# A change to a kernel

A Trainium2 kernel in Tile. Each change is traced through the code before it is run; then its result is given, and at the end why.

## The inputs

From the reference program:

~~~python
D_MODEL = 2048
BATCH = 1
SEQ = 256
DEPTH = 1
MIX_WIDTH = D_MODEL
POOL_WIDTH = MIX_WIDTH // 2
POOL_WINDOWS = (2, 4, 8, 16)
POOL_GROUP = POOL_WIDTH // len(POOL_WINDOWS)
ATTN_WIDTH = MIX_WIDTH - POOL_WIDTH
HEAD_DIM = 128
N_HEADS = ATTN_WIDTH // HEAD_DIM
DILATED_PATTERNS = ((128, 1), (512, 4), (2048, 16))
MAX_WINDOW = max(w for w, _ in DILATED_PATTERNS)
Q_BLOCK = 128
IN_WIDTH = POOL_WIDTH + 3 * ATTN_WIDTH
D_FF = 4 * D_MODEL
NORM_EPS = 1e-6
N_BRANCH = 4
BRANCH_WIDTH = 512
EPS = 1e-6
N_MOD = 6
DA_HEADS = 4
DA_QK_DIM = 64
DA_V_DIM = 128
N_BUCKETS = 32
MAX_DISTANCE = 128
ML_HEADS = 4
ML_DIM = 128
ML_CONV = 4
GLA_HEADS = 4
GLA_DK = 64
GLA_DV = 128
GLA_RANK = 16
GLA_TAU = 16.0
CHUNK = 64
S5_CH = 16
S5_GROUPS = BRANCH_WIDTH // S5_CH
S5_STATE = 64
FFN_HIDDEN = -(-(8 * D_MODEL) // (3 * 256)) * 256
DA_QK_W = DA_HEADS * 2 * DA_QK_DIM
DA_V_W = DA_HEADS * DA_V_DIM
ML_W = ML_HEADS * ML_DIM
GLA_K_W = GLA_HEADS * GLA_DK
GLA_V_W = GLA_HEADS * GLA_DV
def setup_inputs(seed=0):
    out = dict(first_inputs(seed))
    for name, value in second_inputs(seed + 1).items():
        if name != "x":
            out[name + "_2"] = value
    return out
def setup_inputs(seed=0):
    import zlib
    import numpy as np
    out = dict(_drawn_inputs(seed))
    spreads = {}
    factors = {'ada_b_2': 3.315,
     'norm_g_2': 7.569,
     'gla_ba_2': 6.012,
     's5_a_re_2': 64.0,
     's5_a_im_2': 64.0,
     's5_log_dt_2': 64.0,
     's5_b_re_2': 64.0,
     's5_b_im_2': 64.0,
     's5_c_re_2': 64.0,
     's5_c_im_2': 64.0,
     's5_glu_b_2': 64.0,
     'b_gate_2': 36.443,
     'rel_bias_2': 7.784}
    for name, (base, spread) in spreads.items():
        noise = np.random.default_rng([zlib.crc32(name.encode()), seed]).standard_normal(out[name].shape)
        drawn = base * np.exp(spread * noise) if base else spread * noise
        out[name] = __import__('jax').numpy.asarray(drawn.astype(out[name].dtype))
    for name, factor in factors.items():
        out[name] = (out[name] * factor).astype(out[name].dtype)
    return out
~~~

## The kernel

This version passes the check below. Parts that the changes do not touch are left out, as marked.

~~~python
import math
from collections import deque
import numpy as np
import concourse.bass as bass
import concourse.tile as tile
from concourse import mybir
F32 = mybir.dt.float32
F32R = mybir.dt.float32r
U8 = mybir.dt.uint8
AF = mybir.ActivationFunctionType
ALU = mybir.AluOpType
AX = mybir.AxisListType
PSUM = bass.MemoryType.PSUM
# ... lines 14 to 19 stand in the diff
IN_ORDER = (("h", 0), ("u", 6), ("u", 7), ("h", 1), ("h", 2), ("u", 4), ("u", 5), ("h", 3), ("h", 4),
            ("u", 2), ("u", 3), ("h", 5), ("h", 6), ("h", 7), ("u", 0), ("u", 1))
BB = 16
LIMIT = 4.5
BIG = 1.0e30
MAGIC = 12582912.0
_COLS = {}
_n = 0
for _name, _w in (
    ("g_mix", 16), ("pool_scale", 8), ("pool_g", 8), ("attn_g", 8), ("g_mlp", 16), ("g_fin", 16),
# ... lines 30 to 41 left out
def build(tc, I, out, dbg=None, stop=None):
    nc = tc.nc
    V, S, G, E = nc.vector, nc.scalar, nc.gpsimd, nc.tensor
    dbg = dbg or {}
    queued = {"V": 0.0, "A": 0.0}
# ... lines 47 to 51 left out
    def note(e, o, ns):
        queued[e] += (70 if e == "V" else 190) * 1e-3 + free_size(o) * ns * 1e-3
    def act(o, i, f=AF.Identity, scale=1.0, bias=0.0, accum=None):
        if f == AF.Identity and isinstance(bias, float) and bias == 0.0 and isinstance(scale, float):
            f = AF.Copy
        kw = {} if accum is None else {"accum_out": accum}
        S.activation(out=o, in_=i, func=f, scale=scale, bias=bias, **kw)
        note("A", o, 0.833)
    def stt(o, a, s, b, op0, op1, accum=None, eng=None):
        kw = {} if accum is None else {"accum_out": accum}
        (eng or V).scalar_tensor_tensor(out=o, in0=a, scalar=s, in1=b, op0=op0, op1=op1, **kw)
        if eng is None:
            note("V", o, 1.04)
    def tt(o, a, b, op, eng=None):
        (eng or V).tensor_tensor(out=o, in0=a, in1=b, op=op)
        if eng is None:
            note("V", o, 1.04)
    def ts(o, a, s1, op0, s2=None, op1=None, eng=None):
        if op1 is None:
            (eng or V).tensor_scalar(out=o, in0=a, scalar1=s1, scalar2=None, op0=op0)
        else:
            (eng or V).tensor_scalar(out=o, in0=a, scalar1=s1, scalar2=s2, op0=op0, op1=op1)
        if eng is None:
            note("V", o, 0.52)
    MUL, ADD, SUB, MAX, MIN = ALU.mult, ALU.add, ALU.subtract, ALU.max, ALU.min
# ... lines 77 to 79 left out
    base = tc.alloc_tile_pool(name="base", bufs=1, side="left")
    wraw = tc.alloc_tile_pool(name="wraw", bufs=RB, side="left")
    whl = tc.alloc_tile_pool(name="whl", bufs=HB, side="left")
    apool = tc.alloc_tile_pool(name="apool", bufs=16, side="left")
    psum = tc.alloc_tile_pool(name="psum", bufs=1, space=PSUM)
    rstack = []
    def rpool(name, bufs=1):
        p = tc.alloc_tile_pool(name=name, bufs=bufs, side="right", reuse_waits="tile")
        rstack.append(p)
        return p
# ... lines 90 to 93 left out
    def pmm():
        return psum.tile([P, 512], F32, tag="mm", name="mm", bufs=4)
    def psd():
        return psum.tile([P, 512], F32, tag="sd", name="sd", bufs=3)
    def psy():
        return psum.tile([P, 512], F32, tag="sy", name="sy", bufs=1)
    cols = base.tile([P, NCOL], F32, tag="cols", name="cols")
    kc = base.tile([P, NKC], F32, tag="kc", name="kc")
    ones = base.tile([P, 1], F32, tag="ones", name="ones")
    mod = base.tile([P, 96], F32, tag="mod", name="mod")
# ... lines 104 to 108 left out
    def col(name, k=0, n=1):
        c = _COLS[name] + k
        return cols[:, c:c + n]
    def small(tag, w, bufs=2):
        return base.tile([P, w], F32, tag=tag, name=tag, bufs=bufs)
    def sq_tile():
        return base.tile([P, T], F32, tag="sqt", name="sqt", bufs=3)
    def tmp_tile():
        return base.tile([P, T], F32, tag="tmpt", name="tmpt", bufs=3)
    def row_tile(tag):
        return base.tile([P, T], F32, tag=tag, name=tag, bufs=1)
    def atile():
        return apool.tile([P, 512], F32R, tag="A", name="A")
    def split_hi(dst, src, g=None):
        act(dst[:, 0:T], src, scale=1.0 if g is None else g)
    def split_lo(dst, src, g=None):
# ... lines 125 to 128 left out
    def split(dst, src, g=None):
        split_hi(dst, src, g)
        split_lo(dst, src, g)
    class Ssq:
        def __init__(self, tag):
            self.acc = row_tile(tag)
            self.first = True
        def square(self, src, scale=1.0):
            if self.first:
                self.first = False
                act(self.acc, src, AF.Square, scale=scale)
                return lambda: None
            q = sq_tile()
            act(q, src, AF.Square, scale=scale)
            return lambda: tt(self.acc, self.acc, q, ADD)
        def add(self, src, scale=1.0):
            self.square(src, scale)()
    def token_sums(acc, name):
        ps = psd()
        for h in range(2):
            E.matmul(ps[:, h:h + 1], acc[:, h * 128:(h + 1) * 128], ones[:, 0:1], start=True, stop=True)
        return ps
    def rstd(ps, n, w=2, eps=1e-6, tag="rstd"):
        c = small(tag, w)
        ts(c, ps[:, 0:w], 1.0 / n, MUL, eps, ADD)
        act(c, c, AF.Sqrt)
        V.reciprocal(out=c, in_=c)
        return c
    def preload(f):
        act(small("pre", 1), ones, f)
    def bcast(c, dst=None):
        ps = psd()
        for h in range(2):
            E.matmul(ps[:, h * 128:(h + 1) * 128], c[:, h:h + 1].to_broadcast([P, P]), ident, start=True, stop=True)
        if dst is None:
            return ps[:, 0:T]
        act(dst, ps[:, 0:T])
    class Unit:
        def __init__(self, w, nb, mm, fin=None, start=None):
            self.w, self.nb, self.mm, self.fin, self.start = w, nb, mm, fin, start
            self.hi = self.lo = None
            self.urgent = False
    groups = []
    seq = []
    def group(units, phases=None, before=None):
        groups.append((units, phases or [list(range(units[0].nb))], before))
    state = {"dma": 0, "hi": 0, "lo": 0, "done": 0}
    raws = {}
    def issue_dma():
        while state["dma"] < len(seq) and state["dma"] < state["lo"] + RB:
            u = seq[state["dma"]]
            r = wraw.tile([P, 2048], F32, tag="raw", name="raw")
# ... lines 181 to 183 left out
    def pump_hi(most=99):
        while most and state["hi"] < state["dma"] and state["hi"] < state["done"] + HB:
# ... lines 186 to 188 left out
            u.hi = whl.tile([P, 2048], F32R, tag="hi", name="hi")
            act(u.hi[:, 0:w], raws[state["hi"]][:, 0:w])
            state["hi"] += 1
    def pump_lo():
        while state["lo"] < state["hi"]:
# ... lines 194 to 196 left out
            tt(u.lo[:, 0:w], raws.pop(state["lo"])[:, 0:w], u.hi[:, 0:w].bitcast(F32), SUB)
# ... lines 198 to 201 left out
    done = set()
    laters = []
    nexts = []
    def spawn(gen, prio=5):
        clock[1] += 1
        tasks.append([prio, clock[1], gen, 0])
        tasks.sort(key=lambda t: t[:2])
    def slot(force=False):
        clock[0] += 1
        for t in list(tasks):
            if t[3] > clock[0]:
                continue
            if not force and (queued["V"] > LIMIT or queued["A"] > LIMIT):
                break
            try:
                t[3] = clock[0] + (next(t[2]) or 1)
            except StopIteration:
                tasks.remove(t)
    def until(name):
        while name not in done:
            slot(True)
    def drain():
        while tasks:
            slot(True)
    def settle():
        while laters:
            laters.pop(0)()
    def follow():
        now = list(nexts)
        nexts.clear()
        for f in now:
            f()
    def pe_time(us):
        for e in queued:
            queued[e] = max(0.0, queued[e] - us)
    lstack = []
    def run_group(g):
        units, phases, before = g
        if before:
            before()
        for pi, ks in enumerate(phases):
            last = pi == len(phases) - 1
            for u in units:
                if pi == 0 and u.start:
                    u.start(u)
                u.mm(u, ks)
                pe_time(5.25 * len(ks) / 16)
                if last:
                    state["done"] += 1
                    if not u.urgent:
                        pump_hi()
                    follow()
                    if u.fin:
                        u.fin(u)
                    if u.urgent:
                        settle()
                        pump_hi()
                    pump_lo()
# ... lines 260 to 271 stand in the diff
            u.count = 0
        def mm(u, ks):
            for j in ks:
                mm3(u.ps[:, 0:T], u, j, xs[j], u.count == 0, u.count == nb - 1)
                u.count += 1
# ... lines 277 to 282 stand in the diff
            if u.q == 0:
                shared["ps"] = [pmm(), pmm()]
        def mm(u, ks):
            for kk in range(4):
                j = u.q * 4 + kk
                wh = u.hi[:, kk * 512:(kk + 1) * 512]
                wl = u.lo[:, kk * 512:(kk + 1) * 512]
                for t in range(2):
                    xh = xs[j][:, t * 128:(t + 1) * 128]
                    xl = xs[j][:, T + t * 128:T + (t + 1) * 128]
                    ps = shared["ps"][t]
                    E.matmul(ps, xh, wh, start=(j == 0), stop=False)
                    E.matmul(ps, xh, wl, start=False, stop=False)
                    E.matmul(ps, xl, wh, start=False, stop=(j == 15))
        us = []
        for q in range(4):
            u = Unit(ws[q], 16, mm, (lambda u: fin(shared["ps"])) if q == 3 else None, start)
            u.q = q
            us.append(u)
        return us
    wm = I["wm"]
    wi = [0]
    def nextw():
        wi[0] += 1
        return wm[wi[0] - 1]
    env = {}
    X1 = [None] * 16
    XO = [None] * 16
    XM = [None] * 16
    def v_fin(g):
        def fin(pss):
            until("stats")
            for t in range(2):
                act(env["v1"][:, t, g * 512:(g + 1) * 512], pss[t], scale=env["r1c"][:, t:t + 1])
        return fin
    for g in range(2):
        for u in swapped([nextw() for _ in range(4)], X1, v_fin(g)):
            group([u])
    def u_fin(m):
        def fin(ps):
            if m % 2 == 0:
                env["u"] = env["mwork"].tile([P, 2, T], F32, tag="u", name="u", bufs=2)
            tt(env["u"][:, m % 2, :], ps, env["r1b"], MUL)
            if m % 2 == 1:
                spawn(pool_mix(m // 2, env["u"]), 4)
        return fin
    def pool_mix(g, u):
# ... lines 330 to 335 left out
        while step < w:
# ... lines 337 to 346 left out
        ps = psd()
# ... lines 348 to 368 left out
        def fin(ps):
            until("r1b")
            env["q"] = env["awork"].tile([P, T], F32, tag="q", name="q", bufs=2)
            stt(env["q"], ps, 128.0 ** -0.5, env["r1b"], MUL, MUL)
        return fin
    def k_fin(h):
        def fin(ps):
            k = env["awork"].tile([P, T], F32, tag="k", name="k", bufs=2)
            tt(k, ps, env["r1b"], MUL)
            spawn(dil_head(h, env["q"], k), 3)
# ... lines 379 to 381 left out
        ps = psd()
# ... lines 383 to 397 left out
        V.reciprocal(out=dn, in_=dn)
# ... lines 399 to 430 left out
    def wo_unit(m):
        def start(u):
            ps = pmm()
            ps2 = psy() if m == 0 else pmm() if m == 1 else ps
            u.ps = [ps[:, 0:T], ps2[:, T:2 * T]]
            u.n = [0, 0]
        def mm(u, ks):
            for j in ks:
                until(f"pool{j // 2}" if j < 8 else f"head{j - 8}")
                i = j // 8
                mm3(u.ps[i], u, j, XO[j], u.n[i] == 0, u.n[i] == 7)
                u.n[i] += 1
# ... lines 443 to 461 left out
        u.urgent = m >= 14
# ... lines 463 to 468 left out
    us = [wo_unit(m) for m in range(16)]
# ... lines 470 to 472 left out
    FF = [None] * 16
    def up_fin(c, j):
        def fin(ps):
            until("mlp_r")
            z = tmp_tile()
            tt(z, ps, env["r1b"], MUL)
            stt(z, z, 0.0, z, MAX, MUL)
            FF[j] = env["bp"].tile([P, 512], F32R, tag="B", name="B", bufs=BB)
            split_hi(FF[j], z)
            laters.append(lambda: split_lo(FF[j], z))
        return fin
    def down_fin(c, m):
        def fin(ps):
            x = env["x"][:, m, :]
            tt(x, x, ps, ADD)
            if c == 3:
                laters.append(env["ssq_f"].square(x))
                laters.append(env["ssq_g"].square(x, col("g_fin", m)))
        return fin
    LATE = [list(range(14)), [14, 15]]
    for c in range(4):
        us = [dense(nextw(), XM, up_fin(c, j), urgent=j >= 14) for j in range(16)]
        if c == 0:
            group(us[0:2], LATE)
            us = us[2:]
        for u in us:
            group([u])
        us = [dense(nextw(), FF, down_fin(c, m), urgent=c == 3 and m == 15) for m in range(16)]
        group(us[0:2], LATE)
        for u in us[2:]:
            group([u])
    n_block1 = len(groups)
    H = [None] * 16
# ... lines 506 to 508 left out
    def copy_fin(key, tag, scale=1.0, after=None):
        def fin(ps):
            proj[key] = pj(tag)
            act(proj[key], ps, scale=scale)
            if after:
                after()
        return fin
    def silu2_fin(key, tag):
        def fin(ps):
            t = tmp_tile()
            act(t, ps, AF.Tanh, scale=0.5)
            proj[key] = pj(tag)
            stt(proj[key], t, 1.0, ps, ADD, MUL)
        return fin
    def tanh_fin(key, tag, after=None):
        def fin(ps):
            proj[key] = pj(tag)
            act(proj[key], ps, AF.Tanh, scale=0.5)
            if after:
                after()
        return fin
    def conv_fin(key, tag, tile_i, s):
        def fin(ps):
            y = tmp_tile()
            act(y, ps, scale=col("conv", 24 + tile_i))
            proj[key] = pj(tag)
            def taps():
                for j in (2, 1, 0):
                    d = 3 - j
                    stt(y[:, d:T], ps[:, 0:T - d], col("conv", j * 8 + tile_i), y[:, d:T], MUL, ADD)
                nexts.append(silu)
            def silu():
                t = tmp_tile()
                act(t, y, AF.Tanh, scale=0.5)
                ts(y, y, 0.5 * s, MUL)
                stt(proj[key], t, 1.0, y, ADD, MUL)
            laters.append(taps)
        return fin
    def vtok_fin(key, tag, ext=0):
        def fin(pss):
            w = 128 + ext
            v = env["pj"].tile([P, 2, 4, w], F32, tag=tag, name=tag, bufs=1)
            for t in range(2):
                act(v[:, t, :, 0:128], pss[t].rearrange("p (h d) -> p h d", d=128))
            if ext:
                V.memset(v[:, :, :, 128:w], 1.0)
# ... lines 555 to 575 stand in the diff
        group([dense(nextw(), H, silu2_fin(("gr", j), f"pc{4 + j}"))], None, start_d if j == 0 else None)
    for j in range(4):
        group([dense(nextw(), H, conv_fin(("mq", j), f"pb{j}", j, 1.0))])
    for j in range(4):
        group([dense(nextw(), H, conv_fin(("mk", j), f"pb{4 + j}", 4 + j, 128.0 ** -0.5))])
    for u in swapped([nextw() for _ in range(4)], H, vtok_fin("mv", "pvb", 2)):
        group([u])
    for j in range(4):
        group([dense(nextw(), H, tanh_fin(("mo", j), f"pb{8 + j}"))])
    def start_b():
        done.add("b_in")
    def before_a():
        until("c_out")
    for j in range(4):
        group([dense(nextw(), H, copy_fin(("dq", j), f"pc{j}", 0.125))], None, before_a if j == 0 else None)
    for j in range(4):
        group([dense(nextw(), H, copy_fin(("dk", j), f"pc{4 + j}"))], None, start_b if j == 0 else None)
    for u in swapped([nextw() for _ in range(4)], H, vtok_fin("dv", "pv")):
        group([u])
    def start_a():
        done.add("a_in")
    def chain(*fs):
        for f in fs:
            yield from f()
    outs = {}
    ready = {}
    class Work:
        def __init__(self, name):
            self.pool = rpool(name)
        def __call__(self, tag, shape, bufs=1, dt=F32):
            return self.pool.tile(shape, dt, tag=tag, name=tag, bufs=bufs)
        def end(self):
            rfree(self.pool)
    def otile():
        return env["op"].tile([P, 2048], F32R, tag="O", name="O", bufs=1)
    def logsig(x, e):
        act(e, x, AF.Abs)
        act(e, e, AF.Exp, scale=-1.0)
        act(e, e, AF.Ln, bias=1.0)
        stt(x, x, 0.0, e, MIN, SUB)
    def head_scale(ss, gain):
        ts(ss, ss, 1.0 / 128.0, MUL, 1e-6, ADD)
        yield
        act(ss, ss, AF.Sqrt)
        V.reciprocal(out=ss, in_=ss)
        ts(ss, ss, gain, MUL)
    def back(key):
        y, mulkey = ready[key]
        o4 = otile()
        res = [o4[:, 512 * h:512 * h + 512] for h in range(4)]
        for h0 in range(0, 6, 2):
            for h in (h0 - 2, h0 - 1) if h0 else ():
                o = res[h]
                if key == "d":
                    act(o[:, 0:T], y[h], scale=0.25)
# ... lines 631 to 646 left out
    def gla():
# ... lines 648 to 657 left out
        ps = psd()
# ... lines 659 to 664 left out
        ks = [wk("gk", [P, 2, T], 2) for _ in range(2)]
        for i in range(2):
            for m in range(2):
                G.tensor_copy(out=qs[i][:, m], in_=proj[("gq", m)])
                G.tensor_copy(out=ks[i][:, m], in_=proj[("gk", m)])
# ... lines 670 to 760 left out
    def mlstm():
# ... lines 762 to 764 left out
        sm = proj["sm"]
# ... lines 766 to 777 left out
        act(rh, rh, AF.Exp, scale=-1.0)
        yield 2
        ps = psd()
# ... lines 781 to 829 left out
    def diffattn():
# ... lines 831 to 865 left out
        def head(h, bias):
# ... lines 867 to 869 left out
            for m in range(2):
                o = 64 * m
                ps = psd()
# ... lines 873 to 875 left out
                mx = small("mx", 2, 4)
                V.tensor_tensor_reduce(s[:, 0:128], ps[:, 0:128], bias[:, 0:128], 1.0, -3.0e38, ADD, MAX, mx[:, 0:1])
                V.tensor_tensor_reduce(s[:, 128:384], ps[:, 128:384], bias[:, 128:384], 1.0, -3.0e38, ADD, MAX, mx[:, 1:2])
                note("V", s, 1.6)
                ts(mx, mx, -1.0, MUL)
# ... lines 881 to 887 left out
            V.reciprocal(out=dn, in_=dn)
            ts(dn[:, 2:4], dn[:, 2:4], nl, MUL)
            for c0, c1, t in ((0, 128, 0), (128, 384, 1)):
                ts(pr[1][:, c0:c1], pr[1][:, c0:c1], dn[:, 2 + t:3 + t], MUL)
                stt(pr[0][:, c0:c1], pr[0][:, c0:c1], dn[:, t:t + 1], pr[1][:, c0:c1], MUL, ADD)
            yield 2
            pt = psd()
# ... lines 895 to 899 left out
            op = psd()
# ... lines 901 to 903 left out
            for t in range(2):
                sq = sq_tile()
                act(sq[:, 0:128], op[:, t * 128:(t + 1) * 128], AF.Square, accum=ss[:, t * 4 + h:t * 4 + h + 1])
            act(dv[:, :, h, :], op[:, 0:T].rearrange("p (t d) -> p t d", d=128))
            done.add(f"da{h}")
        for h in range(4):
            if h >= 2:
                while f"da{h - 2}" not in done:
                    yield
            bias = nxt
            spawn(head(h, bias), 5)
# ... lines 915 to 918 left out
        while not all(f"da{h}" in done for h in range(4)):
            yield
        yield from head_scale(ss, 0.8)
        dd = dv.rearrange("p t h d -> p (t h) d")
        tt(dd, dd, ss.unsqueeze(2).to_broadcast([P, 8, 128]), MUL)
        wk.end()
# ... lines 925 to 930 stand in the diff
        act(w["dt"], ldt, AF.Exp)
        tt(w["t1"], w["dt"], are, MUL)
        act(w["mag"], w["t1"], AF.Exp)
        tt(w["th"], w["dt"], aim, MUL)
        ts(w["k"], w["th"], 1.0 / (2 * math.pi), MUL, MAGIC, ADD)
        ts(w["k"], w["k"], -MAGIC, ADD)
# ... lines 937 to 939 left out
        for c in (c1, c2, c3):
            stt(w["th"], w["k"], -c, w["th"], MUL, ADD)
        ts(w["th"], w["th"], 3.1415925, MIN, -3.1415925, MAX)
        ts(w["rho"], w["th"], 1.0 / (2 * math.pi), MUL)
        ts(w["rhi"], w["rho"], MAGIC / 4096.0, ADD)
        ts(w["rhi"], w["rhi"], -MAGIC / 4096.0, ADD)
        for i, c in enumerate((c1, c2, c3)):
            stt(w["t1"], w["rhi"], -c, w["th"] if i == 0 else w["t1"], MUL, ADD)
        ts(w["rlo"], w["t1"], 1.0 / (2 * math.pi), MUL)
        yield
        act(w["t1"], w["th"], AF.Sin)
        act(w["t2"], w["th"], AF.Sin, scale=0.5)
        tt(w["abi"], w["t1"], w["mag"], MUL)
        tt(w["t2"], w["t2"], w["t2"], MUL)
        ts(w["t2"], w["t2"], -2.0, MUL, 1.0, ADD)
        tt(w["abr"], w["t2"], w["mag"], MUL)
        ts(w["abr"], w["abr"], -1.0, ADD)
# ... lines 957 to 959 left out
        V.reciprocal(out=w["rd"], in_=w["t1"])
# ... lines 961 to 966 left out
        tt(w["t1"], w["t1"], w["t2"], SUB)
# ... lines 968 to 970 left out
        for i in range(2):
            G.memset(bbd[i], 0.0)
        z2 = []
        def table(s):
            f = wk("s_f", [P, T])
            kk = wk("s_k", [P, T])
            act(kk, iota, scale=w["rho"][:, s:s + 1], bias=MAGIC)
            yield
            tab = tabs[s] = wk("s_tab", [P, 2, T], 2)
            ts(kk, kk, -MAGIC, ADD)
            stt(f, iota, w["rhi"][:, s:s + 1], kk, MUL, SUB)
            stt(f, iota, w["rlo"][:, s:s + 1], f, MUL, ADD)
            ts(f, f, 0.5, MIN, -0.5, MAX)
# ... lines 984 to 991 left out
        for ut in range(4):
            us = slice(4 * ut, 4 * ut + 4)
# ... lines 994 to 1018 left out
            for r in range(4):
# ... lines 1020 to 1036 left out
                for i in range(2):
                    V.tensor_tensor_scan(t1[:, i], mg, t3[:, i], 0.0, MUL, ADD)
                    note("V", t1[:, i], 2.1)
# ... lines 1040 to 1044 left out
                tt(t1[:, 0], t2[:, 0], t2[:, 1], SUB)
# ... lines 1046 to 1053 left out
            stt(y, u, col("s5_d", ut), yp[:, 0:T], MUL, ADD)
            yield
            g = wk("s_k", [P, T])
            act(g, y, AF.Square)
            ts(g, g, 0.044715, MUL, 1.0, ADD)
            tt(g, g, y, MUL)
            yield
            act(g, g, AF.Tanh, scale=math.sqrt(2.0 / math.pi))
            stt(u, g, 1.0, y, ADD, MUL)
# ... lines 1063 to 1065 left out
        ts(hb, col("glu_b", 0, 4), 0.5, MUL)
        gates = []
        for m in range(4):
# ... lines 1069 to 1071 left out
            ps = psd()
# ... lines 1073 to 1077 left out
            act(t, ps[:, 0:T], AF.Tanh, scale=0.25, bias=hb[:, m:m + 1])
            gates.append(t)
        yield
        for m in range(4):
            stt(z2[m], gates[m], 1.0, z2[m], ADD, MUL)
        done.add("d_ready")
        ready["d"] = (z2, None)
    B2 = [None] * 16
    gt = {}
    def gate_fin(i, m):
        def fin(ps):
            t = env["tp"].tile([P, T], F32, tag="gt", name="gt", bufs=4)
            act(t, ps, AF.Tanh, scale=0.5, bias=hbg[:, i * 16 + m:i * 16 + m + 1])
# ... lines 1091 to 1097 stand in the diff
            pass
        def mm(u, ks):
            xs = outs[key]
            for mi in range(4):
                m = m0 + mi
                ps = pmm()
                for k in range(4):
                    mm3(ps[:, 0:T], u, mi * 4 + k, xs[k], k == 0, k == 3)
                mg = env["mg"][:, m, :]
                if pi == 0:
                    stt(mg, gt[m], 1.0, ps[:, 0:T], ADD, MUL)
                else:
                    t = tmp_tile()
                    stt(t, gt[m], 1.0, ps[:, 0:T], ADD, MUL)
                    tt(mg, mg, t, ADD)
                if pi == 3:
                    nexts.append(lambda m=m, mg=mg: b2_split(m, mg))
        return Unit(nextw(), 16, mm, None, start)
    def before_pass(pi, key):
        def f():
            if pi == 0:
                start_a()
            else:
                until(key + "_ready")
                spawn(back(key), 1)
        return f
    def before_branch(pi, key):
        def f():
            until(key + "_out")
            if pi == 0:
                mgp = tc.alloc_tile_pool(name="mgp", bufs=1, side="left", reuse_waits="tile")
                lstack.append(mgp)
                env["mg"] = mgp.tile([P, 16, T], F32, tag="mg", name="mg")
            if pi == 3:
                env["end_branches"]()
        return f
    ORDER = (("c", 2), ("b", 1), ("a", 0), ("d", 3))
    for pi, (key, bi) in enumerate(ORDER):
        for mq in range(4):
            for mi in range(4):
                m = mq * 4 + mi
                group([dense(nextw(), H, gate_fin(bi, m))], None, before_pass(pi, key) if m == 0 else None)
            group([branch_unit(pi, key, mq * 4)], None, before_branch(pi, key) if mq == 0 else None)
    def mix_fin(m):
        def fin(ps):
            f = env["ssq_x"].square(ps)
            act(env["mg"][:, m, :], ps, scale=env["s1"][:, m:m + 1])
            laters.append(f)
        return fin
    n_mix = len(groups)
    us = [dense(nextw(), B2, mix_fin(m), urgent=m == 15) for m in range(16)]
    def before_mix():
        env["start_mix"]()
    group(us[0:2], LATE, before_mix)
    for u in us[2:]:
# ... lines 1153 to 1169 stand in the diff
    def ffo_fin(c, m):
        def fin(ps):
            f = env["mg"][:, m, :]
            if c == 0:
                act(f, ps)
            else:
                tt(f, f, ps, ADD)
            if c == 2:
                g = env["ssq_x"].square(f)
                act(f, f, scale=env["c3"][:, m:m + 1])
                laters.append(g)
        return fin
    def before_ffn():
        env["start_ffn"]()
    wf = I["wf"]
# ... lines 1185 to 1197 stand in the diff
        for u in us[2:]:
            group([u])
    assert wi[0] == wm.shape[0], (wi[0], wm.shape)
    for units, phases, before in groups:
        for u in units:
            seq.append(u)
    def ada(tile, bufs, n0, n1, name, gaps=(1,)):
        ts_ = []
        at = [n0]
        lag = bufs - 1
        def take():
            t = ts_.pop(0)
            stt(t, t, 1.0, env["cs"], MUL, MUL, accum=mod[:, at[0]:at[0] + 1])
            at[0] += 1
        while "cs" not in done:
            yield
        for n in range(n0, n1 + max(lag, 1)):
# ... lines 1215 to 1217 left out
            if n < n1:
                ts_.append(tile())
                nc.sync.dma_start(out=ts_[-1], in_=I["ada"][n])
# ... lines 1221 to 1223 left out
        done.add(name)
    def make_cs(pool):
        env["cs"] = pool.tile([P, 2048], F32, tag="cs", name="cs")
        nc.sync.dma_start(out=env["cs"], in_=I["c"].to_broadcast([P, 2048]))
        def silu():
            yield 4
            act(env["cs"], env["cs"], AF.Silu)
            done.add("cs")
        done.discard("cs")
        spawn(silu())
    env["dram"] = tc.alloc_tile_pool(name="dram", bufs=1, space=DRAM)
    with tc.manual_schedule():
        xin = I["x"]
        nc.sync.dma_start(out=cols, in_=I["cols"])
        xp = tc.alloc_tile_pool(name="xp", bufs=1, side="left", reuse_waits="tile")
        lstack.extend([base, wraw, whl, apool, xp])
        x0 = env["x"] = xp.tile([P, 16, T], F32, tag="x", name="x")
        bp = rpool("bp")
        env["bp"] = bp
        x0p = rpool("x0p")
# ... lines 1244 to 1248 left out
        V.memset(ones, 1.0)
        ts(hbg, col("b_gate", 0, 64), 0.5, MUL)
        env["psg"] = small("psg", 8, 1)
# ... lines 1252 to 1267 left out
        env["r1b"] = row_tile("r1b")
        def first_stats():
# ... lines 1270 to 1282 left out
            done.add("stats")
            yield
            bcast(env["r1c"], env["r1b"])
            done.add("r1b")
        spawn(first_stats(), 0)
        env["ssq_p"] = Ssq("ssqp")
        env["ssq_a"] = Ssq("ssqa")
        for j in range(16):
            XO[j] = bp.tile([P, 512], F32R, tag="B", name="B", bufs=BB)
        cur = [0]
        def run_until(n):
            while cur[0] < n:
                run_group(groups[cur[0]])
                cur[0] += 1
        def finish():
            while rstack:
                rfree(rstack[-1])
            for p in reversed(lstack):
                p.release()
            psum.release()
            env["dram"].release()
        run_until(32)
# ... lines 1305 to 1311 left out
        env["ssq_m"] = Ssq("ssqm")
        run_until(46)
        rfree(env["mwork"])
        rfree(env["awork"])
        adap = rpool("adap")
        make_cs(adap)
        spawn(ada(lambda: adap.tile([P, 2048], F32, tag="ada", name="ada", bufs=3), 3, 0, 80, "ada", (2, 1)), 9)
        env["ssq_f"] = Ssq("ssqp")
        env["ssq_g"] = Ssq("ssqa")
        run_until(n_block1 - 6)
        until("ada")
        rfree(adap)
        ab = mod[:, 0:80]
        tt(ab, ab, col("ada_b", 0, 80), ADD)
        s0 = small("s0", 16, 1)
        ts(s0, mod[:, 16:32], 1.0, ADD)
        tt(s0, s0, col("g_fin", 0, 16), MUL)
        tt(s0, s0, col("ng", 0, 16), MUL)
        s1 = small("s1", 16, 1)
        tt(s1, mod[:, 32:48], col("ng", 16, 16), MUL)
        env["s1"] = s1
# ... lines 1333 to 1381 stand in the diff
            rfree(pjp)
            cs2 = rpool("cs2")
            make_cs(cs2)
            b2 = env["bp2"] = tc.alloc_tile_pool(name="bp2", bufs=1, side="left", reuse_waits="tile")
            lstack.append(b2)
        def start_mix():
            follow()
            xp2 = rpool("xp2")
            env["x"] = xp2.tile([P, 16, T], F32, tag="x2", name="x2")
            for i in range(4):
# ... lines 1392 to 1415 stand in the diff
        env["end_branches"], env["start_mix"], env["start_ffn"] = end_branches, start_mix, start_ffn
        if stop == "branch":
            run_until(n_mix)
            drain()
# ... lines 1420 to 1426 stand in the diff
        run_until(len(groups) - 1)
        preload(AF.Sqrt)
        run_until(len(groups))
        drain()
        rb = bcast(rstd(token_sums(env["ssq_x"].acc, "x"), 2048.0))
        x, mg = env["x"], env["mg"]
        for k in range(16):
            tt(mg[:, k], mg[:, k], rb, MUL)
# ... lines 1435 to 1446 left out
def _constants():
# ... lines 1448 to 1470 left out
    j, tt = p[:, None], p[None, :]
    for lv, half in enumerate((64, 32, 16, 8, 4, 2, 1)):
# ... lines 1473 to 1589 left out
~~~

## The check

Each version is built for the chip and then run in the instruction-level simulator with its race detector on. The run must end, and the outputs must be finite and agree with the reference within bounds. A version can fail by a data race, a semaphore race, a deadlock, NaN or inf, wrong values, a read of memory that it has not written, or a refusal by the build. The simulator fills memory that was never written with NaN and refuses most reads of bytes that still belong to an earlier tile. Tile gives a tile its slot at its first write; tiles of one tag take their slots in the order in which the code first writes them, while other ready work may be reordered; a deadlock over slots is found when the kernel is built.

## Change 1, to the kernel above

~~~diff
--- before.py
+++ after.py
@@ -14,6 +14,7 @@
 DRAM = bass.MemoryType.DRAM
 P = 128
 T = 256
+ZT = 258
 KT = 16
 RB = 3
 HB = 3
@@ -260,12 +261,12 @@
                     settle()
                 if len(ks) >= 8 or last and len(phases) > 3:
                     slot()
-    def mm3(ps, u, j, x, start, stop):
+    def mm3(ps, u, j, x, start, stop, n=T):
         wh = u.hi[:, j * 128:(j + 1) * 128]
         wl = u.lo[:, j * 128:(j + 1) * 128]
-        E.matmul(ps, wh, x[:, 0:T], start=start, stop=False)
-        E.matmul(ps, wh, x[:, T:2 * T], start=False, stop=False)
-        E.matmul(ps, wl, x[:, 0:T], start=False, stop=stop)
+        E.matmul(ps, wh, x[:, 0:n], start=start, stop=False)
+        E.matmul(ps, wh, x[:, n:2 * n], start=False, stop=False)
+        E.matmul(ps, wl, x[:, 0:n], start=False, stop=stop)
     def dense(w, xs, fin, nb=KT, urgent=False):
         def start(u):
             u.ps = pmm()
@@ -277,6 +278,38 @@
         u = Unit(w, nb, mm, lambda u: fin(u.ps[:, 0:T]), start)
         u.urgent = urgent
         return u
+    ahead = {"row": None, "fins": []}
+    def dense_ahead(w, zs, fin):
+        def start(u):
+            u.ps = pmm()
+        def mm(u, ks):
+            for j in ks:
+                mm3(u.ps[:, 0:ZT], u, j, zs[j], j == 0, j == 15, ZT)
+        def end(u):
+            def normed():
+                c = small("zc", 1, 3)
+                ts(c, u.ps[:, T:T + 1], 1.0, MUL)
+                z = tmp_tile()
+                tt(z, u.ps[:, 0:T], ahead["row"], MUL)
+                ts(z, z, c, ADD)
+                fin(z)
+            if ahead["row"] is None:
+                ahead["fins"].append(normed)
+            else:
+                normed()
+        return Unit(w, KT, mm, end, start)
+    def norm_known(row):
+        ahead["row"] = row
+        for f in ahead["fins"]:
+            f()
+        ahead["fins"].clear()
+    def shift_columns(z, shift):
+        b = shift.to_broadcast([P, 2])
+        G.tensor_copy(out=z[:, T:ZT], in_=b)
+        tt(z[:, ZT + T:2 * ZT], b, z[:, T:ZT].bitcast(F32), SUB, G)
+    def scaled_split(z, src, g):
+        act(z[:, 0:T], src, scale=g)
+        stt(z[:, ZT:ZT + T], src, g, z[:, 0:T].bitcast(F32), MUL, SUB)
     def swapped(ws, xs, fin):
         shared = {}
         def start(u):
@@ -555,21 +588,18 @@
             proj[key] = v
         return fin
     OUTER = [[k] for k in range(16)]
-    units2 = [dense(nextw(), H, copy_fin("sm", "sm"))]
-    for j in range(2):
-        units2.append(dense(nextw(), H, copy_fin(("gk", j), f"pc{j}")))
-    for j in range(2):
-        units2.append(dense(nextw(), H, copy_fin(("gq", j), f"pc{2 + j}", 0.125)))
-    group(units2[0:2], OUTER)
-    for u in units2[2:]:
-        group([u])
-    def start_c():
-        env["s5work"] = Work("s5")
-        spawn(chain(gla, mlstm, diffattn), 5)
+    Z1 = [None] * 16
+    N_AHEAD = 6
+    units2 = [("sm", "sm", 1.0), (("gk", 0), "pc0", 1.0), (("gk", 1), "pc1", 1.0),
+              (("gq", 0), "pc2", 0.125), (("gq", 1), "pc3", 0.125)]
+    units2 += [(("s5u", j), f"s5u{j}", 1.0) for j in range(4)]
+    for i, (key, tag, scale) in enumerate(units2):
+        if i < N_AHEAD:
+            group([dense_ahead(nextw(), Z1, copy_fin(key, tag, scale))])
+        else:
+            group([dense(nextw(), H, copy_fin(key, tag, scale))], None, (lambda: env["end_ahead"]()) if i == N_AHEAD else None)
     def start_d():
         spawn(s5(), 6)
-    for j in range(4):
-        group([dense(nextw(), H, copy_fin(("s5u", j), f"s5u{j}"))], None, start_c if j == 0 else None)
     for u in swapped([nextw() for _ in range(4)], H, vtok_fin("gv", "pv")):
         group([u])
     for j in range(4):
@@ -925,6 +955,8 @@
         done.add("a_ready")
         ready["a"] = (dv, None)
     def s5():
+        while "spilled" not in done:
+            yield
         wk = env["s5work"]
         are, aim, ldt = col("a_re", 0, 16), col("a_im", 0, 16), col("log_dt", 0, 16)
         w = {n: wk("s_" + n, [P, 16]) for n in ("dt", "mag", "th", "k", "t1", "t2", "rho", "rhi", "rlo", "abr", "abi", "fr", "fi", "rd")}
@@ -1091,7 +1123,7 @@
             gt[m] = t
         return fin
     def b2_split(m, mg):
-        B2[m] = env["bp2"].tile([P, 512], F32R, tag="B2", name="B2", bufs=BB)
+        B2[m] = env["bp2"].tile([P, 2 * ZT], F32R, tag="B2", name="B2", bufs=BB)
         split(B2[m], mg, 0.5)
     def branch_unit(pi, key, m0):
         def start(u):
@@ -1153,17 +1185,23 @@
         group([u], None, (lambda: env["before_last_mix"]()) if u is us[15] else None)
     H2 = [None] * 16
     F2 = [None] * 16
+    Z2 = [None] * 16
     def ffa_fin(j):
         def fin(ps):
             t = env["tp"].tile([P, T], F32, tag="gt", name="gt", bufs=4)
             act(t, ps, AF.Silu)
             gt["a"] = t
         return fin
-    def ffg_fin(j):
+    def ffg_fin(c, j):
         def fin(ps):
             z = tmp_tile()
             tt(z, gt["a"], ps, MUL)
-            F2[j] = env["bp2"].tile([P, 512], F32R, tag="B2", name="B2", bufs=BB)
+            if c == 0 and j < 4:
+                if j == 0:
+                    env["f2"] = otile()
+                F2[j] = env["f2"][:, 512 * j:512 * j + 512]
+            else:
+                F2[j] = env["bp2"].tile([P, 2 * ZT], F32R, tag="B2", name="B2", bufs=BB)
             split_hi(F2[j], z)
             laters.append(lambda: split_lo(F2[j], z))
         return fin
@@ -1185,13 +1223,19 @@
     for c, n in enumerate((16, 16, 12)):
         us = []
         for j in range(n):
-            us.append(dense(nextw(), H2, ffa_fin(j)))
-            us.append(dense(nextw(), H2, ffg_fin(j), urgent=j >= n - 2))
+            for fin in (ffa_fin(j), ffg_fin(c, j)):
+                if c == 0 and len(us) < N_AHEAD:
+                    us.append(dense_ahead(nextw(), Z2, fin))
+                else:
+                    us.append(dense(nextw(), H2, fin, urgent=j >= n - 2 and len(us) % 2 == 1))
         if c == 0:
             group(us[0:2], OUTER, before_ffn)
-            us = us[2:]
+            for u in us[2:N_AHEAD]:
+                group([u])
+            group([us[N_AHEAD]], None, lambda: env["end_ahead2"]())
+            us = us[N_AHEAD + 1:]
         for u in us:
-            group([u])
+            group([u], None, (lambda: env["start_ada2"]()) if c == 1 and u is us[0] else None)
         us = [dense(nextw() if n == 16 else wf[m], F2, ffo_fin(c, m), nb=n, urgent=c == 2 and m == 15) for m in range(16)]
         late = [list(range(n - 2)), [n - 2, n - 1]]
         group(us[0:2], late)
@@ -1333,49 +1377,79 @@
         s2 = small("s2", 16, 1)
         ts(s2, mod[:, 64:80], 1.0, ADD)
         tt(s2, s2, col("ng", 32, 16), MUL)
-        run_until(n_block1 - 1)
-        preload(AF.Sqrt)
-        run_until(n_block1)
+        x = env["x"]
+        zp = tc.alloc_tile_pool(name="zp", bufs=1, side="left", reuse_waits="tile")
+        lstack.append(zp)
+        z1 = zp.tile([P, 16, 2 * ZT], F32R, tag="z", name="z")
+        nz = 0
+        for i in range(6):
+            run_until(n_block1 - 5 + i)
+            for k in range(nz, min(nz + 3, 11 + i)):
+                Z1[k] = z1[:, k]
+                shift_columns(Z1[k], mod[:, k:k + 1])
+                scaled_split(Z1[k], x[:, k], s0[:, k:k + 1])
+                nz += 1
+            if i == 4:
+                preload(AF.Sqrt)
+        assert nz == 16
         if stop == "mlp":
             dump("dx", env["x"])
             dump("dmod", mod[:, 0:80])
             return finish()
-        ps = psd()
-        for i, n in enumerate(("ssq_f", "ssq_g")):
-            for h in range(2):
-                E.matmul(ps[:, 2 * i + h:2 * i + h + 1], env[n].acc[:, h * 128:(h + 1) * 128], ones[:, 0:1], start=True, stop=True)
-        rc = small("rc", 4)
-        ts(rc, ps[:, 0:4], 1.0 / 2048.0, MUL)
-        ts(rc[:, 0:2], rc[:, 0:2], 1e-6, ADD)
-        stt(rc[:, 2:4], rc[:, 0:2], 1e-6, rc[:, 2:4], MUL, ADD)
-        act(rc, rc, AF.Sqrt)
-        V.reciprocal(out=rc, in_=rc)
-        rr = bcast(rc[:, 2:4])
-        x = env["x"]
         def modulate(dst, k, src, s, shift, rb):
             z = tmp_tile()
             stt(z, src, s[:, k:k + 1], rb, MUL, MUL)
             act(dst[:, 0:T], z, bias=mod[:, shift + k:shift + k + 1])
             stt(dst[:, T:], z, mod[:, shift + k:shift + k + 1], dst[:, 0:T].bitcast(F32), ADD, SUB)
-        for k in range(16):
-            H[k] = atile()
-            modulate(H[k], k, x[:, k], s0, 0, rr)
         rfree(bp)
         env["tp"] = rpool("tp")
-        op = env["op"] = rpool("op")
         pjp = env["pj"] = rpool("pjp")
         x2d = env["dram"].tile([P, 16, T], F32, tag="x2d", name="x2d")
-        def spill():
+        def into_block2():
+            ps = psd()
+            for i, n in enumerate(("ssq_f", "ssq_g")):
+                for h in range(2):
+                    E.matmul(ps[:, 2 * i + h:2 * i + h + 1], env[n].acc[:, h * 128:(h + 1) * 128], ones[:, 0:1], start=True, stop=True)
+            rc = small("rc", 4)
+            ts(rc, ps[:, 0:4], 1.0 / 2048.0, MUL)
+            ts(rc[:, 0:2], rc[:, 0:2], 1e-6, ADD)
+            stt(rc[:, 2:4], rc[:, 0:2], 1e-6, rc[:, 2:4], MUL, ADD)
+            yield
+            act(rc, rc, AF.Sqrt)
+            V.reciprocal(out=rc, in_=rc)
+            yield
+            row = row_tile("ssqa")
+            bcast(rc[:, 2:4], row)
             bcast(rc[:, 0:2], env["r1b"])
-            yield
+            norm_known(row)
+            for k in range(16):
+                H[k] = atile()
+                modulate(H[k], k, x[:, k], s0, 0, row)
+                if k in (5, 10):
+                    yield
+            done.add("H")
+            for k in range(16):
+                tt(x[:, k], x[:, k], env["r1b"], MUL, G)
+                ts(x[:, k], x[:, k], col("g_fin", k), MUL, eng=G)
+            while "ahead" not in done:
+                yield
+            yield
+            lstack.pop().release()
             for i in range(4):
-                for k in range(4 * i, 4 * i + 4):
-                    stt(x[:, k], x[:, k], col("g_fin", k), env["r1b"], MUL, MUL)
                 nc.sync.dma_start(out=x2d[:, 4 * i:4 * i + 4], in_=x[:, 4 * i:4 * i + 4])
-                yield
+            yield 2
             lstack.pop().release()
+            op = env["op"] = tc.alloc_tile_pool(name="op", bufs=1, side="left", reuse_waits="tile")
+            lstack.append(op)
+            env["s5work"] = Work("s5")
             done.add("spilled")
-        spawn(spill(), 0)
+        def end_ahead():
+            until("H")
+            done.add("ahead")
+            ahead["row"] = None
+        env["end_ahead"] = end_ahead
+        spawn(into_block2(), 0)
+        spawn(chain(gla, mlstm, diffattn), 5)
         def end_branches():
             drain()
             env["s5work"].end()
@@ -1392,24 +1466,38 @@
                 nc.sync.dma_start(out=env["x"][:, 4 * i:4 * i + 4], in_=x2d[:, 4 * i:4 * i + 4])
             env["ssq_x"] = Ssq("ssqm")
         def start_ffn():
-            spawn(ada(lambda: otile().bitcast(F32), 1, 80, 96, "ada3", (4,)), 9)
             rb = bcast(rstd(token_sums(env["ssq_x"].acc, "x"), 2048.0))
             x, mg = env["x"], env["mg"]
-            sq = Ssq("ssqp")
-            pend = []
+            acc = row_tile("ssqp")
             for k in range(16):
+                Z2[k] = env["bp2"].tile([P, 2 * ZT], F32R, tag="B2", name="B2", bufs=BB)
+                shift_columns(Z2[k], mod[:, 48 + k:49 + k])
                 tt(mg[:, k], mg[:, k], rb, MUL)
                 tt(x[:, k], x[:, k], mg[:, k], ADD)
-                pend.append(sq.square(x[:, k]))
-                if k >= 2:
-                    pend.pop(0)()
-            for f in pend:
-                f()
-            rb = bcast(rstd(token_sums(sq.acc, "x"), 2048.0))
-            for k in range(16):
-                H2[k] = atile()
-                modulate(H2[k], k, x[:, k], s2, 48, rb)
+                scaled_split(Z2[k], x[:, k], s2[:, k:k + 1])
+                q = acc if k == 0 else sq_tile()
+                act(q, x[:, k], AF.Square)
+                if k:
+                    tt(acc, acc, q, ADD, G)
             env["ssq_x"] = Ssq("ssqm")
+            def into_ffn():
+                c = rstd(token_sums(acc, "x"), 2048.0)
+                yield
+                row = row_tile("ssqa")
+                bcast(c, row)
+                norm_known(row)
+                for k in range(16):
+                    H2[k] = atile()
+                    modulate(H2[k], k, x[:, k], s2, 48, row)
+                    if k in (5, 10):
+                        yield
+                done.add("H2")
+            spawn(into_ffn(), 0)
+        def end_ahead2():
+            until("H2")
+        def start_ada2():
+            spawn(ada(lambda: otile().bitcast(F32), 1, 80, 96, "ada2", (3,)), 9)
+        env["end_ahead2"], env["start_ada2"] = end_ahead2, start_ada2
         def before_last_mix():
             preload(AF.Sqrt)
         env["before_last_mix"] = before_last_mix
@@ -1420,7 +1508,7 @@
             dump("mg", env["mg"])
             return finish()
         run_until(len(groups) - 24)
-        until("ada3")
+        until("ada2")
         tt(mod[:, 80:96], mod[:, 80:96], col("ada_b", 80, 16), ADD)
         c3 = env["c3"] = small("c3", 16, 1)
         tt(c3, mod[:, 80:96], col("ng", 48, 16), MUL)
~~~

### Trace

**Step 1. The diff, in order.**
- `ZT = 258`; `mm3` gains a width `n`, so ahead operands are [P, 516].
- `dense_ahead`: takes a `pmm()` tile (tag "mm", 4 bufs) and defers its finish into `ahead["fins"]` until `norm_known`. Tags "zc" and "tmpt" are used.
- `shift_columns`, `scaled_split`: write columns 0:256, 256:258, 258:514 and 514:516 of a Z tile.
- First projections: six units from `Z1`, then `H`, with `end_ahead` before unit 6. The gla chain is spawned earlier.
- `s5` waits on "spilled"; "B2" tiles grow to 2064 bytes.
- FFN: six ahead units on `Z2`; `F2[0:4]` of c = 0 live in the "O" tile; ada moves to c = 1.
- Block change: pool `zp`, task `into_block2`, `op` moved to the left stack, and s5's pool made after the spill.
- `start_ffn`: builds `Z2`, then spawns `into_ffn`. "ada3" becomes "ada2".

**Step 2. Does `mm3` with n = 258 stay legal?** The output is `u.ps[:, 0:ZT]`, 1032 bytes, inside one 2 KiB bank. The moving reads are 0:258 and 258:516 of a 516-wide tile. Each unit opens with `j == 0` and owns its bank, so the start flag clears nobody else's bits. The three products use every column that Step 1 lists as written.

**Step 3. Algebra and operands.** Column 256 accumulates W·shift, and `normed` forms product × row + that column, which equals W·(x·s·r + shift). `tt(z, u.ps[:, 0:T], ahead["row"], MUL)` has one PSUM input and `c` is a [P,1] SBUF scalar. The Trainium skill's PSUM page forbids GpSimd any PSUM operand; `shift_columns` touches only SBUF, as do the G multiplications on `x`.

**Step 4. Are Z1's sources final?** At i = 0, `run_until(n_block1 - 5)` has finished m = 10, and k runs 0..2. At i = 3, k is 9..11 with m = 13 done. At i = 4, `min(15, 15)` gives 12..14 with m = 14 done. At i = 5, k = 15 with m = 15 done. `down_fin` updates `x` directly in its finish, and `mod[:, 0:80]` got its bias earlier.

**Step 5. Block 2: is `norm_known` traced before the four "mm" slots run out?** `into_block2` has priority 0 and reaches `norm_known` at its third resume. Per unit V gains about 2.2 (`pump_lo`, 70 ns + 2048 × 1.04 ns) and A about 1.9, while `pe_time` removes 5.25. Before unit 0, V holds only the last splits and finishes, at most about 4. After unit 0 it is near 2.2, below `LIMIT = 4.5`. The resumes fall after units 0, 1 and 2, so the deferred finishes of three tiles are traced before unit 4 asks for a fifth tile.

**Step 6. Pools at the block change.** When "ahead" is set, `lstack` ends with xp, zp; the first pop releases zp, the second xp, and then op is pushed below mgp and bp2. Work("s5") is made before `done.add("spilled")`, and s5 waits for that. Whether gla also waits, and how `rfree` treats order, stands in left-out lines; no verdict is drawn.

**Step 7. B2 and O rotation.** Z2[0..15] take the sixteen B2 slots after mix has read the old ones. F2[0..3] use `otile()`, free after branch "d". F2[4] comes at unit 9, after the last Z2 reader, unit 5. ada2 takes "O" at the first c = 1 group, after c = 0's down units. Every old reader precedes the new writer in code order.

**Step 8. FFN: the same question as Step 5.** `start_ffn` notes on V, per k, `tt(mg...)`, `tt(x...)` and the `stt` of `scaled_split`: 3 × (0.07 + 0.266) = 1.01, so 16.1 over 16 trips. G work is not noted. A gets 2 × 0.403 × 16 = 12.9. Carry from the last mix unit is roughly 2.5 on V.

V starts near 18.7. The first group is `group(us[0:2], OUTER, before_ffn)`: each step removes 5.25/16 = 0.328, and `slot()` runs only in the last phase.
- u0: 18.7 − 31 × 0.328 + 2.2 ≈ 10.7; `queued["V"] > LIMIT` breaks.
- u1: − 0.33 + 2.2 ≈ 12.6; breaks.
- u2: − 5.25 + 2.2 ≈ 9.5; breaks.
- u3: ≈ 6.5; breaks.

Does the estimated carry decide it? With carry 0, u3 ends near 4.0, which admits only the first resume. That stops at `yield` after `rstd`; `norm_known` needs the second.

**Step 9. What unit 4 meets.** No forced slot precedes it: `end_ahead2`, which calls `until("H2")`, stands before unit 6. Thus u0..u3 hold all four "mm" tiles, with their reads still in `ahead["fins"]`. Unit 4's `u.ps = pmm()` needs u0's slot at its first matmul. That slot frees after `normed` of u0, which reads `row`. `row` comes from the matmuls in `bcast(c, row)`, traced after unit 4's matmuls.

Under `tc.manual_schedule()` this is taken as queue order, and the tensor-engine page says matmuls start and complete in program order. PE then waits for V, V for ACT's copy into `row`, and ACT for a later PE matmul: a cycle.

**Step 10. Could reordering break the cycle?** The `bcast` matmuls use tag "sd" and do not depend on unit 4, so a scheduler free to hoist them would escape. The name `manual_schedule` and the kernel's hand-kept task queue point to code order. `free_size` is also unseen, but its use in `note` fits elements per partition.

**Step 11. Weighing.** Block 2 clears its slots in time; the FFN does not, because 16.1 µs of V work closes the slot gate for the first units. The forecast is a slot deadlock over "mm", found when the kernel is built. The remaining doubt is reordering.

Verdict before the run: it deadlocks (chance of passing: 30 in 100).

### Result

The version deadlocked.

~~~text
DeadlockException: Deadlock detected!
Tile mm_21294 (needed by I-21295, InstMatmult from kernel.py::267) is waiting for a slot of tag 'mm' (without tag= or offset=, a tile's tag is its name) of pool 'psum' (bufs=4); all of that tag's slots are held by mm_21074, mm_21078, mm_21184, mm_21239.
Tile hi_21343 (needed by I-21344, InstActivation from kernel.py::59) is waiting for a slot of tag 'hi' (without tag= or offset=, a tile's tag is its name) of pool 'whl' (bufs=3); all of that tag's slots are held by hi_21178, hi_21233, hi_21288.
Tile raw_21347 (needed by I-21348, InstDMACopy from kernel.py::182) is waiting for a slot of tag 'raw' (without tag= or offset=, a tile's tag is its name) of pool 'wraw' (bufs=3); all of that tag's slots are held by raw_21182, raw_21237, raw_21292.
If the tiles on a line above must be live at the same time, raise bufs= for their tag or give some of them another tag.
  line 1673, in kernel: with tile.TileContext(nc) as tc:
~~~

## Trying a fix

Step 9: mm_21294 is unit 4; mm_21074, mm_21078, mm_21184 and mm_21239 are u0 to u3, unread in `ahead["fins"]`. A repair can force `norm_known` before a fifth tile; `dense_ahead` covers both blocks. Its batched finishes must also settle their `split_lo` calls, which hold "tmpt" slots.

~~~diff
--- before.py
+++ after.py
@@ -282,4 +282,6 @@
     def dense_ahead(w, zs, fin):
         def start(u):
+            while len(ahead["fins"]) > 3:
+                slot(True)
             u.ps = pmm()
         def mm(u, ks):
@@ -303,4 +305,5 @@
         for f in ahead["fins"]:
             f()
+            settle()
         ahead["fins"].clear()
     def shift_columns(z, shift):
~~~

Two forced resumes of `into_ffn` put the row broadcast and all four reads ahead of unit 4. Without `settle()`, six `modulate` tiles would follow a pending `split_lo` over three "tmpt" slots, a second cycle; settling per finish closes it. Block 2 clears its list unforced. What remains open is what the deadlock hid: pool space, the spill and the values. That weighs moderately against a pass. Chance of passing: 73 in 100.

The patched version passed the check.

The pass confirms the missing resumes, forced before unit 4. The loop over `slot(True)` cures the fault. The pass does not prove "must also settle" or a "second cycle": at most two `split_lo` calls pend, so one of three "tmpt" slots stays free for `modulate`. `settle()` adds order on V, untested alone; the `split_lo` body is left out. A `before` function on the group of `us[4]` could force the resumes instead; that was not tried. The patched version was not run on a chip.

## Why change 1 failed

The rule comes from the code and the message: a tile of a full tag needs a release, and here the release is written later. A tag's slots are taken from those that are free, so a tile kept for a later read blocks the tag only when no other slot is free.

Before the change, `start_ffn` computed the norm before the first unit, and each unit's finish read its own tile at once.

On a chip. The build stops while the instructions are being ordered, so no program exists and nothing reaches a chip.

The trace in hindsight. The forecast was right. Steps 8 and 9 decided it and hold: four deferred finishes, a closed gate, unit 4 as the fifth tile. The figures 10.7, 12.6, 9.5 and 6.5 follow from the assumed carry of 2.5, which was a guess. The tile ids settle it: units 2, 3 and 4 are 55 apart, which is 49 for a tile and 48 matmuls plus 6 for raw, hi and lo work, and the pair before them takes 110, so even the first resume emitted nothing. Step 10's doubt about reordering is settled by the message. Step 5's claim for block 2 is borne out so far as the build got past it to the FFN units. Step 6 rested on left-out `rfree` and gla lines; the patched version passed with them unchanged.

To carry over. When a change defers the reads that free a rotating tile to a background task, count the units issued before that task must run against `bufs`, and work the task's gate through with the load that the same change puts on it.
